# Two-block sequence model with linear, recurrent, local and cross attention

A Trainium2 kernel in raw Bass, and a series of changes to it. Each change is traced through the code, then its result is given.

The kernel keeps 1024 tokens of width 1024 in `resid` and passes them through normalisation, projections, gated mixing, feed-forward, recurrent and attention stages. Each engine is wrapped in a `Queue` whose calls wait for the marks in `after`, wait for the queue's own previous instruction when `chain` holds, and then add one to that engine's `done` semaphore. Weights arrive through four panel slots loaded from the SP queue, and matmuls rotate over eight PSUM banks; `pr.free` records which marks release a slot, bank or buffer. `repeat` emits a hardware loop with a barrier before and after it, carries marks from one trip to the next, and scales semaphore counts by the increments of one trip.

## The inputs

The reference program's inputs, by name, type and shape:

~~~text
x: float32 [1, 1024, 1024]
c: float32 [1, 1024]
ln0_g: float32 [1024]
ln0_b: float32 [1024]
w_ada: float32 [1, 1024, 6144]
b_ada: float32 [1, 6144]
w_in: float32 [1, 1024, 3608]
dn_conv: float32 [1, 4, 1536]
dn_a_log: float32 [1, 4]
dn_dt_bias: float32 [1, 4]
dn_norm_g: float32 [1, 128]
gla_w_gate2: float32 [1, 16, 256]
gla_b_gate: float32 [1, 256]
gla_norm_g: float32 [1, 128]
w_o: float32 [1, 1024, 1024]
ln1_g: float32 [1, 1024]
ln1_b: float32 [1, 1024]
ffn_w_up: float32 [1, 1024, 5632]
ffn_conv: float32 [1, 3, 5632]
ffn_conv_b: float32 [1, 5632]
ffn_w_down: float32 [1, 2816, 1024]
ln2_g: float32 [1, 1024]
ln2_b: float32 [1, 1024]
mem_2: float32 [1, 256, 1024]
positions_2: int32 [1, 1024]
norm_mix_g_2: float32 [1, 1024]
w_in_2: float32 [1, 1024, 2560]
conv_w_2: float32 [1, 4, 512]
conv_b_2: float32 [1, 512]
rg_a_w_2: float32 [1, 2, 8, 64, 64]
rg_a_b_2: float32 [1, 2, 8, 64]
rg_x_w_2: float32 [1, 2, 8, 64, 64]
rg_x_b_2: float32 [1, 2, 8, 64]
rg_lambda_2: float32 [1, 2, 512]
w_out_2: float32 [1, 1024, 1024]
norm_cross_g_2: float32 [1, 1024]
norm_mem_g_2: float32 [1, 1024]
w_cq_2: float32 [1, 1024, 512]
w_ck_2: float32 [1, 1024, 512]
w_cv_2: float32 [1, 1024, 512]
w_co_2: float32 [1, 512, 1024]
norm_mlp_g_2: float32 [1, 1024]
w_mlp_in_2: float32 [1, 1024, 4096]
w_mlp_out_2: float32 [1, 4096, 1024]
norm_final_g_2: float32 [1024]
~~~

## The kernel

This version passes the check below. Parts that the changes do not touch are left out, as marked.

~~~python
import math
from contextlib import ExitStack, contextmanager
import concourse.bass as bass
from concourse import mybir
F32 = mybir.dt.float32
I32 = mybir.dt.int32
ALU = mybir.AluOpType
ACT = mybir.ActivationFunctionType
AX = mybir.AxisListType.X
P = 128
BANK = 512
D = 1024
KD = D // P
T = 1024
NT = T // P
HALVES = T // BANK
EPS = 1e-6
ALPHA = 2.0 ** 0.25
DN_HEADS, GLA_HEADS = 4, 4
DN_W, GLA_W, GLA_K = 512, 512, 64
O_Q, O_K, O_V, O_Z, O_A = 0, 512, 1024, 1536, 2048
O_GQ, O_GK, O_GV, O_GG, O_GR = 2056, 2312, 2568, 3080, 3592
RANK = 16
TAU = 16.0
GC = 64
NGC = T // GC
FF = 2816
NFF = FF // P
HEADS, HD = 8, 64
RADIUS = 64
MEM = 256
CROSS = 4
FF2 = 4096
NFF2 = FF2 // P
PANEL = 2048
SLOTS = 4
class Mark:
    def __init__(self, signal, count, loop, back=0):
        self.signal, self.count, self.loop, self.back = signal, count, loop, back
    def value(self, program):
        if self.loop is None:
            return self.count * self.signal.step
        per = self.loop.per(self.signal)
        if program.loop is self.loop:
            return program.loop.i * (per * self.signal.step) + (self.count - self.back * per) * self.signal.step
        return (self.count + (self.loop.n - 1) * per) * self.signal.step
class Signal:
    def __init__(self, program, name, step=1):
        self.sem = program.stack.enter_context(program.nc.semaphore(name))
        self.program, self.name, self.step, self.count = program, name, step, 0
        program.signals.append(self)
    def inc(self, ins):
        ins.then_inc(self.sem, self.step)
        self.count += 1
        return Mark(self, self.count, self.program.loop)
class Queue:
    def __init__(self, program, engine, name, chain):
        self.program, self.engine, self.name, self.chain, self.last = program, engine, name, chain, None
        self.done = Signal(program, f"{name}_done")
        self.passed = {}
    def wait(self, *marks):
        need = {}
        for m in marks:
            here = m.loop is not None and m.loop is self.program.loop
            order = (1, -m.back, m.count) if here else (0, 0, m.value(self.program))
            if m.signal.name not in need or need[m.signal.name][0] < order:
                need[m.signal.name] = (order, m)
        need = {name: m for name, (_, m) in need.items()}
        for m in need.values():
            v = m.value(self.program)
            if self.program.loop is None:
                if self.passed.get(m.signal.name, 0) >= v:
                    continue
                self.passed[m.signal.name] = v
            self.engine.wait_ge(m.signal.sem, v)
    def __call__(self, f, *args, after=(), chain=None, **kw):
        own = [self.last] if (self.chain if chain is None else chain) and self.last is not None else []
        self.wait(*after, *own)
        self.last = self.done.inc(f(*args, **kw))
        return self.last
class Loop:
    def __init__(self, program, name, n, i):
        self.program, self.name, self.n, self.i = program, name, n, i
        self.start = {s.name: s.count for s in program.signals}
    def per(self, signal):
        return self.program.plan.get(self.name, {}).get("per", {}).get(signal.name, 0)
class Program:
    def __init__(self, nc, plan, stack):
        self.nc, self.plan, self.stack = nc, plan, stack
        self.signals, self.loop, self.free, self.new_plan = [], None, {}, {}
        self.pe = Queue(self, nc.tensor, "pe", False)
        self.v = Queue(self, nc.vector, "dve", True)
        self.a = Queue(self, nc.scalar, "act", True)
        self.g = Queue(self, nc.gpsimd, "pool", True)
        self.sp = Queue(self, nc.sync, "sp", False)
        self.engines = [self.pe, self.v, self.a, self.g]
    def barrier(self):
        marks = [Mark(q.done, q.done.count, None) for q in self.engines if q.done.count]
        for q in self.engines:
            q.wait(*marks)
            q.last = None
    @contextmanager
    def repeat(self, name, n):
        self.barrier()
        carried = self.plan.get(name, {}).get("free", {})
        for key in carried:
            if key.startswith("slot"):
                self.sp.wait(*self.free.get(key, ()))
        before = dict(self.free)
        with self.nc.Fori(0, n) as i:
            loop = Loop(self, name, n, i)
            self.loop = loop
            by_name = {s.name: s for s in self.signals}
            for key, marks in carried.items():
                self.free[key] = [Mark(by_name[s], loop.start[s] + k, loop, 1) for s, k in marks]
            for q in self.engines:
                q.last = self.free.get(f"last_{q.name}", [None])[0]
            yield i
            for q in self.engines:
                if q.last is not None:
                    self.free[f"last_{q.name}"] = [q.last]
            per = {s.name: s.count - loop.start.get(s.name, 0) for s in self.signals}
            free = {key: [(m.signal.name, m.count - loop.start[m.signal.name]) for m in marks]
                    for key, marks in self.free.items()
                    if any(m.loop is loop and not m.back for m in marks) and marks is not before.get(key)}
            self.new_plan[name] = {"per": per, "free": free}
            self.loop = None
        for s in self.signals:
            if s.name in loop.start:
                s.count = loop.start[s.name] + n * per[s.name]
        for q in self.engines + [self.sp]:
            q.passed = {}
            q.last = None
        self.barrier()
def build(nc, dram, plan):
    with ExitStack() as stack:
        program = Program(nc, plan, stack)
        emit(nc, program, stack, dram)
        return program.new_plan
def softplus(x, out, one, A, V, act, dve, after):
    V(dve.tensor_scalar, out[:], x[:], 0.0, None, ALU.max)
    m = V(dve.scalar_tensor_tensor, x[:], out[:], -2.0, x[:], ALU.mult, ALU.add)
    A(act.activation, x[:], x[:], ACT.Exp, after=[m])
    m = A(act.activation, x[:], x[:], ACT.Ln, bias=one[:], scale=1.0)
    return V(dve.tensor_tensor, out[:], out[:], x[:], ALU.add, after=[m])
def emit(nc, pr, stack, dram):
    PE, V, A, G, SP = pr.pe, pr.v, pr.a, pr.g, pr.sp
# ... lines 148 to 150 left out
    def sb(name, shape, dt=F32, where=None):
        times[name] = times.get(name, 0) + 1
        name = name if times[name] == 1 else f"{name}_{times[name]}"
        return (where or stack).enter_context(nc.sbuf_tensor(name, shape, dt))
    def spread(ap, axis, n):
        a = ap.unsqueeze(axis)
        shape = list(a.shape)
        shape[axis] = n
        return a.broadcast_to(shape)
    def loads(name):
        return Signal(pr, f"{name}_loaded", 16)
    vectors_loaded = loads("vectors")
    banks = [stack.enter_context(nc.psum_tensor(f"bank{n}", [P, BANK], F32)) for n in range(8)]
    turn = [0]
    def bank():
        n = turn[0] % 8
        turn[0] += 1
        PE.wait(*pr.free.get(f"bank{n}", ()))
        return n, banks[n]
    def emptied(n, *marks):
        pr.free[f"bank{n}"] = list(marks)
    panels = [sb(f"panel{n}", [P, PANEL]) for n in range(SLOTS)]
    arrived = [Signal(pr, f"panel{n}_arrived", 16) for n in range(SLOTS)]
    slot_turn = [0]
    def load_panel(*sources):
        n = slot_turn[0] % SLOTS
        slot_turn[0] += 1
        SP.wait(*pr.free.get(f"slot{n}", ()))
        a, b, c = sources[0].shape[1], len(sources), sources[0].shape[2]
        view = panels[n][:, 0:a * b * c].rearrange("p (a b c) -> p a b c", a=a, b=b)
        for g, src in enumerate(sources):
            mark = arrived[n].inc(nc.sync.dma_start(view[:, :, g, :], src))
        return n, view.rearrange("p a b c -> p a (b c)"), mark
    def used(n, mark):
        pr.free[f"slot{n}"] = [mark]
    def rows_of(w, r0, nr, c0, ncol):
        return w[bass.ds(r0, nr) if not isinstance(r0, int) else slice(r0, r0 + nr),
                 bass.ds(c0, ncol) if not isinstance(c0, int) else slice(c0, c0 + ncol)].rearrange(
                     "(k p) c -> p k c", p=P)
    def dump(name, ap):
        if name in debug:
            pr.barrier()
            SP.wait(*[Mark(q.done, q.done.count, None) for q in pr.engines if q.done.count])
            m = loads("dump_" + name).inc(nc.sync.dma_start(debug[name], ap))
            for q in pr.engines:
                q.wait(m)
    ident = sb("ident", [P, P])
# ... lines 198 to 223 left out
    for name, ap in vectors:
# ... lines 225 to 231 left out
        while done < n:
            tile, row = divmod(at + done, P)
            take = min(n - done, P - row)
            m_vec = vectors_loaded.inc(nc.sync.dma_start(vec_rows[row:row + take, tile, :], flat[done:done + take, :]))
            done += take
    def col(name, n=0, count=1):
        return cols[:, first_col[name] + n:first_col[name] + n + count]
    PE.wait(m_vec, G.last)
    for n in range(n_vt):
# ... lines 241 to 247 left out
    ft = sb("ft", [P, KD, T])
    def rsqrt(out, in_, bias_tile, scale, after=()):
        A(act.activation, out, in_, ACT.Ln, bias=bias_tile, scale=scale, after=after)
        return A(act.activation, out, out, ACT.Exp, scale=-0.5)
    eps_col = sb("eps_col", [P, 1])
    V(dve.memset, eps_col[:], EPS)
    eps_q = sb("eps_q", [P, 1])
    V(dve.memset, eps_q[:], EPS * P)
    stats = sb("stats", [P, 2, 6])
    moments = sb("moments", [P, 2])
    held = sb("held", [P, 1])
    rstd = sb("rstd", [P, 1])
    def to_features(src, dst, tok0, n_tok, scale, bias, after):
        for q in range(KD // 4):
            b, ps = bank()
            PE.wait(*after)
            for k in range(4):
                m = te.transpose(ps[:, k * P:k * P + n_tok], src[0:n_tok, (4 * q + k) * P:(4 * q + k + 1) * P],
                                 ident[0:n_tok, 0:n_tok])
            m = PE.done.inc(m)
            ends = []
            for k in range(4):
                kk = 4 * q + k
                o = dst[:, kk, bass.ds(tok0, n_tok)]
                if q == 0:
                    e = V(dve.tensor_scalar, o, ps[:, k * P:k * P + n_tok], scale(kk),
                          bias(kk) if bias else None, ALU.mult, ALU.add if bias else ALU.bypass,
                          after=[m], chain=False)
                elif bias:
                    e = A(act.activation, o, ps[:, k * P:k * P + n_tok], ACT.Identity, scale=scale(kk),
                          bias=bias(kk), after=[m], chain=False)
                else:
                    e = A(act.activation, o, ps[:, k * P:k * P + n_tok], ACT.Copy, scale=scale(kk), after=[m],
                          chain=False)
                ends.append(e)
            emptied(b, ends[-1])
        pr.free["xhat"] = [m]
        return ends[-1]
    def rms_heads(ps, m, tmp, out, gain):
        flat = tmp[:].rearrange("p a b -> p (a b)")
        m = A(act.activation, flat, ps[:], ACT.Square, after=[m, *pr.free.get("sq", ())])
        b, ps2 = bank()
        m = PE(te.matmul, ps2[:], ones[:], flat, start=True, stop=True, after=[m])
        A(act.activation, flat, ps2[:], ACT.Ln, bias=eps_col[:], scale=1.0 / P, after=[m])
        emptied(b, A.last)
        m = A(act.activation, flat, flat, ACT.Exp, scale=-0.5)
        m = V(dve.scalar_tensor_tensor, out, ps[:].rearrange("p (h c) -> p h c", h=4), gain, tmp[:], ALU.mult,
              ALU.mult, after=[m])
        pr.free["sq"] = [m]
        return m
    def layer_norm_tile(x, row_g, row_b, after=()):
        for n in range(2):
            V(dve.bn_stats, stats[:, n, :], x[:, n * BANK:(n + 1) * BANK], after=after)
        V(dve.memset, held[:], 0.0)
        V(dve.bn_aggr, moments[:], stats[:].rearrange("p a b -> p (a b)"), chain=False)
        m = rsqrt(rstd[:], moments[:, 1:2], eps_col[:], 1.0, after=[V.last])
        n = V(dve.tensor_scalar, xhat[:], x, moments[:, 0:1], rstd[:], ALU.subtract, ALU.mult,
              after=[m, *pr.free.get("xhat", ())])
        V(dve.tensor_tensor, x, xhat[:], row_g, ALU.mult)
        V(dve.tensor_tensor, x, x, row_b, ALU.add)
        return n
    square, xhat, norm_rows = None, None, None
    @contextmanager
    def norm_space():
        nonlocal square, xhat, norm_rows
        pr.barrier()
        with ExitStack() as ph:
            norm_rows = sb("norm_rows", [P, 2, D], where=ph)
            xhat = sb("xhat", [P, D], where=ph)
            square = sb("square", [P, D], where=ph)
            yield ph
            pr.barrier()
    def rms_norm_tile(x, out, after=()):
        A(act.activation, square[:], x, ACT.Square, accum_out=moments[:, 0:1], after=after)
        m = rsqrt(rstd[:], moments[:, 0:1], eps_col[:], 1.0 / D, after=pr.free.get("rstd", ()))
        m = V(dve.tensor_scalar, out, x, rstd[:], None, ALU.mult, after=[m, *pr.free.get("xhat", ())])
        pr.free["rstd"] = [m]
        return m
    b1 = ExitStack()
    gate_row = sb("gate_row", [P, 2, D])
    in_scale = sb("in_scale", [P, 2, KD])
    in_bias = sb("in_bias", [P, 2, KD])
    mod_row = sb("mod_row", [P, 6, D], where=b1)
    with ExitStack() as ph:
        cond = sb("cond", [P, KD], where=ph)
        cond_b = sb("cond_b", [P, KD, P], where=ph)
        A(act.activation, cond[:], col("c", 0, KD), ACT.Silu, after=[cols_ready])
# ... lines 335 to 340 left out
        with pr.repeat("ada", 6) as i:
            for n in range(2):
                b, ps = bank()
                for h in range(2):
                    s, w, m = load_panel(rows_of(w_ada, 0, D, i * D + (2 * n + h) * 256, 256))
                    PE.wait(m)
                    for k in range(KD):
                        mm = te.matmul(ps[:, h * 256:(h + 1) * 256], cond_b[:, k, :], w[:, k, :],
                                       start=(k == 0), stop=(k == KD - 1))
                    mm = PE.done.inc(mm)
                    used(s, mm)
                o = mod_row[:, bass.ds(i, 1), n * BANK:(n + 1) * BANK].rearrange("p a b -> p (a b)")
                emptied(b, V(dve.tensor_tensor, o, ps[:], o, ALU.add, after=[mm]))
    dump("mod", mod_row[0:1, :, :].rearrange("p a b -> p (a b)"))
    SH_A, SC_A, GT_A, SH_F, SC_F, GT_F = range(6)
# ... lines 356 to 371 left out
    def load_norm_rows(g, b=None):
        SP.wait(*[Mark(q.done, q.done.count, None) for q in (V, A) if q.done.count])
        sig = loads(f"rows_{g}")
        m = sig.inc(nc.sync.dma_start(norm_rows[:, 0, :], vector_of(g).partition_broadcast(P)))
        if b:
            m = sig.inc(nc.sync.dma_start(norm_rows[:, 1, :], vector_of(b).partition_broadcast(P)))
        return m
    def vector_of(name):
        v = dram[name]
        return v[0] if len(v.shape) == 2 else v
    nsp = norm_space()
    nsp.__enter__()
# ... lines 384 to 393 left out
    def project(w, c0, n_cols, done, width=None):
        for base in range(0, n_cols, 256):
            n_here = min(256, n_cols - base)
            s, wt, m = load_panel(rows_of(w, 0, D, c0 + base, n_here))
            PE.wait(m)
            for c in range(0, n_here, P):
                cw = min(P, n_here - c)
                for h in range(HALVES):
                    b, ps = bank()
                    for k in range(KD):
                        mm = te.matmul(ps[0:cw, :], wt[:, k, c:c + cw], ft[:, k, h * BANK:(h + 1) * BANK],
                                       start=(k == 0), stop=(k == KD - 1))
                    mm = PE.done.inc(mm)
                    emptied(b, done((base + c) // P, h, ps[0:cw, :], mm))
            used(s, mm)
    def project_tokens(src, n_k, w, r0, take):
        for h in range(2):
            parts = [load_panel(rows_of(w, r0 + 4 * P * n, 4 * P, h * BANK, BANK)) for n in range(n_k // 4)]
            PE.wait(*[m for _, _, m in parts])
            for n in range(NT):
                b, ps = bank()
                for k in range(n_k):
                    m = te.matmul(ps[:], src(k, n), parts[k // 4][1][:, k % 4, :], start=(k == 0),
                                  stop=(k == n_k - 1))
                m = PE.done.inc(m)
                emptied(b, take(h, n, ps, m))
            for s, _, _ in parts:
                used(s, m)
# ... lines 422 to 434 left out
    def causal_conv(buf, n, w, n_taps, bias=None, conv=conv):
        lead = 3 - (n_taps - 1)
        V(dve.tensor_scalar, conv[n][:], buf[:, lead:lead + T], w(0), bias, ALU.mult,
          ALU.add if bias is not None else ALU.bypass, after=pr.free.get(f"conv{n}", ()))
        for j in range(1, n_taps):
            V(dve.scalar_tensor_tensor, conv[n][:], buf[:, lead + j:lead + j + T], w(j), conv[n][:], ALU.mult,
              ALU.add)
        return V.last
# ... lines 443 to 445 left out
        def done(c, h, ps, m):
            n = c % 2
            m = A(act.copy, pre[n][:, 3 + h * BANK:3 + (h + 1) * BANK], ps,
                  after=[m, *(pr.free.get(f"pre{n}", ()) if h == 0 else ())], chain=False)
            if h == HALVES - 1:
                V.wait(m)
                r = causal_conv(pre[n], n, lambda j: tap_now[:, c, j:j + 1], 4)
                pr.free[f"pre{n}"] = [r]
                pr.free[f"conv{n}"] = [A(act.activation, dst(c), conv[n][:], ACT.Silu, after=[r], chain=False)]
            return m
# ... lines 456 to 465 left out
    with ExitStack() as ph:
# ... lines 467 to 470 left out
        one = sb("one_col", [P, 1], where=ph)
        SP.wait(Mark(V.done, V.done.count, None), Mark(A.done, A.done.count, None))
        sig = loads("ab")
        sig.inc(nc.sync.dma_start(w_ab[:], rows_of(w_in, 0, D, O_A, 8)))
# ... lines 475 to 494 left out
    SCALE_Q = DN_W // DN_HEADS
    dn = ExitStack()
    H4 = DN_HEADS
    def four(name):
        return sb(name, [P, H4, P], where=dn)
    def words(t):
        return t[:].rearrange("p a b -> p (a b)")
# ... lines 502 to 525 left out
    V(dve.memset, state[:], 0.0)
    def per_head(ps, lhs, rhs_of, after, start=True, stop=True):
        PE.wait(*after)
        for h in range(H4):
            m = te.matmul(ps[:, h * P:(h + 1) * P], lhs(h), rhs_of(h), start=start, stop=stop)
        return PE.done.inc(m)
# ... lines 532 to 652 left out
    def gqk_done(c, h, ps, m):
        return A(act.mul, g_qk[:, c, h * BANK:(h + 1) * BANK], ps, GLA_K ** -0.5 if c < 2 else 1.0, after=[m],
                 chain=False)
# ... lines 656 to 667 left out
    with ExitStack() as ph:
# ... lines 669 to 674 left out
        one = sb("one_col2", [P, 1], where=ph)
        SP.wait(Mark(V.done, V.done.count, None), Mark(A.done, A.done.count, None))
        sig = loads("gate")
        sig.inc(nc.sync.dma_start(w_r[:], rows_of(w_in, 0, D, O_GR, RANK)))
# ... lines 679 to 712 left out
    def gls(name, shape):
        return sb(name, shape, where=gl)
# ... lines 715 to 728 left out
    with pr.repeat("gla", NT) as i:
# ... lines 730 to 741 left out
        for h in range(GLA_HEADS):
            m = te.matmul(ps[:, h * P:(h + 1) * P], k_inv[:, h, :], g_qk[:, h // 2, tok], start=True, stop=True)
        m = PE.done.inc(m)
        pr.free["k_inv"] = [m]
# ... lines 746 to 754 left out
        for c in range(2):
            rows = slice(c * GC, (c + 1) * GC)
            m_kt = A(act.copy, kd_tok[rows, c, :, :], ps[rows, 0:2 * P].rearrange("p (a b) -> p a b", a=2),
                     after=[m, *pr.free.get("kd_tok", ())])
        emptied(b0, m_kt)
# ... lines 760 to 763 left out
        for c in range(2):
            PE.wait(*pr.free.get("st_g", ()))
            for h in range(GLA_HEADS):
                m = te.matmul(ps[:, h * P + c * GC:h * P + (c + 1) * GC], st_g[:, h, :],
                              g_qk[:, h // 2, bass.ds(i * P + c * GC, GC)], start=False, stop=(h == 3 and c == 1))
            m_o = PE.done.inc(m)
            b1_, ps1 = bank()
            PE.wait(m_kt)
            for p in range(2):
                m = te.matmul(ps1[:, p * 2 * P:(p + 1) * 2 * P], kd_tok[:, c, p, :], v_t[:, p * 2 * P:(p + 1) * 2 * P],
                              start=True, stop=True)
            m = PE.done.inc(m)
            for h in range(GLA_HEADS):
                rows = slice((h % 2) * GLA_K, (h % 2 + 1) * GLA_K)
                V(dve.scalar_tensor_tensor, st_g[rows, h, :], st_g[rows, h, :], gl_t[rows, h // 2, c:c + 1],
                  ps1[rows, h * P:(h + 1) * P], ALU.mult, ALU.add, after=[m, m_o, m_gl], chain=True)
            emptied(b1_, V.last)
            pr.free["st_g"] = [V.last]
# ... lines 782 to 786 left out
    with ExitStack() as ph:
        gate = [sb(f"gate{n}", [P, BANK], where=ph) for n in range(2)]
        with pr.repeat("gates", 2) as i:
            def gate_done(c, h, ps, m):
                n = h % 2
                m = A(act.activation, gate[n][:], ps, ACT.Silu, after=[m, *pr.free.get(f"gate{n}", ())], chain=False)
                o = mixed[:, bass.ds(i * 4 + c, 1), h * BANK:(h + 1) * BANK].rearrange("p a b -> p (a b)")
                pr.free[f"gate{n}"] = [V(dve.tensor_tensor, o, o, gate[n][:], ALU.mult, after=[m], chain=False)]
                return m
            project(w_in, i * (O_GG - O_Z) + O_Z, 512, gate_done)
        dump("o_mix", mixed[:])
        def residual(h, n, ps, m):
            g = gate[n % 2]
            r = resid[:, n, h * BANK:(h + 1) * BANK]
            e = V(dve.tensor_tensor, g[:], ps[:], gate_row[:, 0, h * BANK:(h + 1) * BANK], ALU.mult, after=[m])
            V(dve.scalar_tensor_tensor, r, r, ALPHA, g[:], ALU.mult, ALU.add)
            return e
        project_tokens(lambda k, n: mixed[:, k, n * P:(n + 1) * P], 8, dram["w_o"][0], 0, residual)
        pr.barrier()
    mixed_space.close()
    with norm_space():
        m_rows = load_norm_rows("ln1_g", "ln1_b")
        V.wait(m_rows)
        with pr.repeat("norm1", NT) as i:
            x = resid[:, bass.ds(i, 1), :].rearrange("p a b -> p (a b)")
            m = layer_norm_tile(x, norm_rows[:, 0, :], norm_rows[:, 1, :])
            to_features(xhat, ft, i * P, P, lambda k: in_scale[:, 1, k:k + 1], lambda k: in_bias[:, 1, k:k + 1], [m])
    dump("x1", resid[:])
    dump("h1", ft[:])
    with ExitStack() as ph:
# ... lines 817 to 830 left out
        def project_down(n_units, hidden, w, row_of, acc):
            for u in range(n_units):
                s, wt, m = load_panel(rows_of(w, row_of(u), P, 0, D))
                PE.wait(m, *hidden[u][1])
                for n in range(NT):
                    for h in range(2):
                        b, ps = bank()
                        m = PE(te.matmul, ps[:], hidden[u][0][:, n * P:(n + 1) * P],
                               wt[:, 0, h * BANK:(h + 1) * BANK], start=True, stop=True)
                        o = acc[:, n, h * BANK:(h + 1) * BANK]
                        emptied(b, V(dve.tensor_tensor, o, o, ps[:], ALU.add, after=[m], chain=False))
                used(s, m)
                pr.free[f"hid{u}"] = [m]
        with pr.repeat("ffn", NFF // 2) as i:
            m_taps = V(dve.tensor_copy, tap_now[:], taps[:, :, bass.ds(i * 2, 2), :])
            hidden = []
            for u in range(2):
                s, wt, m = load_panel(*[rows_of(w_up, 0, D, (i * 2 + u) * P + g * FF, P) for g in range(2)])
                PE.wait(m)
                for g in range(2):
                    for h in range(HALVES):
# ... lines 852 to 855 left out
                        mm = PE.done.inc(mm)
                        m = A(act.copy, pre[g][:, 3 + h * BANK:3 + (h + 1) * BANK], ps[:],
                              after=[mm, *(pr.free.get(f"pre{g}", ()) if h == 0 else ())], chain=False)
                        emptied(b, m)
                    V.wait(m, *pr.free.get(f"fconv{g}", ()))
# ... lines 861 to 888 left out
    with ExitStack() as ph:
        def rg(name, shape):
            return sb(name, shape, where=ph)
# ... lines 892 to 922 left out
        with pr.repeat("rglru", 4) as i:
# ... lines 924 to 953 left out
            for z in range(2):
                for ty, dst in ((0, ra), (1, ri)):
                    for h in range(HALVES):
                        hs = slice(h * BANK, (h + 1) * BANK)
                        b, ps = bank()
                        mm = PE(te.matmul, ps[:], gw_now[:, ty * 2 + z, :], uc[:, hs], start=True, stop=True)
                        m = A(act.activation, dst[:, hs], ps[:], ACT.Sigmoid,
                              bias=par[:, 5 + ty * 2 + z:6 + ty * 2 + z],
# ... lines 962 to 974 left out
                if z == 0:
                    V(dve.tensor_tensor_scan, h_f[:], a_[:], th[:], 0.0, ALU.mult, ALU.add)
                else:
                    V(dve.tensor_tensor_scan, ri[:, ::-1], a_[:, ::-1], th[:, ::-1], 0.0, ALU.mult, ALU.add)
                pr.free["th"] = [V.last]
# ... lines 980 to 987 left out
    with ExitStack() as ph:
# ... lines 989 to 993 left out
        turns_i = pos_i
        SP.wait(Mark(V.done, V.done.count, None), Mark(A.done, A.done.count, None), Mark(PE.done, PE.done.count, None))
        sig = loads("positions")
        sig.inc(nc.sync.dma_start(inv_freq[:], dram["inv_freq"]))
# ... lines 998 to 1007 left out
            V(dve.scalar_tensor_tensor, out[:], turns[:], -C1, ang[:], ALU.mult, ALU.add)
            V(dve.scalar_tensor_tensor, out[:], turns[:], -C2, out[:], ALU.mult, ALU.add)
            V(dve.scalar_tensor_tensor, out[:], turns[:], -C3, out[:], ALU.mult, ALU.add)
            V(dve.tensor_scalar, out[:], out[:], quarter * 2 * math.pi, math.pi, ALU.add, ALU.min)
            m = V(dve.tensor_scalar, out[:], out[:], -math.pi, None, ALU.max)
            A(act.activation, out[:], out[:], ACT.Sin, after=[m])
        for q in (0, 2):
            V(dve.tensor_scalar, sin[32 * q:32 * q + 32, :], sin[32 * q:32 * q + 32, :], -1.0, None, ALU.mult,
              after=[A.last])
        V.wait(A.last, V.last)
        def rope_into(dst):
            def done(c, h, ps, m):
                n = h % 2
                hs = slice(h * BANK, (h + 1) * BANK)
                V(dve.tensor_tensor, t_cos[n][:], ps, cos[:, hs], ALU.mult, after=[m, *pr.free.get(f"rope{n}", ())],
                  chain=False)
                for q in range(4):
                    o, i_ = 32 * q, 32 * (q ^ 1)
                    e = V(dve.tensor_tensor, t_sin[n][o:o + 32, :], ps[i_:i_ + 32, :], sin[o:o + 32, hs], ALU.mult,
                          chain=False)
                pr.free[f"rope{n}"] = [G(pool.tensor_tensor, dst[:, c, hs], t_cos[n][:], t_sin[n][:], ALU.add,
                                         after=[e])]
                return e
            return done
        project(w_in2, 0, 512, rope_into(mix2))
        project(w_in2, 512, 512, rope_into(k_feat))
        pr.barrier()
    halves = [load_panel(rows_of(w_in2, 4 * P * n, 4 * P, 1024, 512)) for n in range(2)]
    PE.wait(*[m for _, _, m in halves])
    for n in range(NT):
# ... lines 1038 to 1043 left out
    for s, _, _ in halves:
        used(s, m)
    dump("rq", mix2[:, 0:4, :])
    dump("rk", k_feat[:])
    pr.barrier()
    SPAN = 2 * T - P
# ... lines 1050 to 1076 left out
    def softmax_rows(s, n_keys, st, after):
        V(dve.tensor_reduce, st[:, 0:1], s[:, 0:n_keys], AX, ALU.max, after=after)
        m = V(dve.tensor_scalar, st[:, 1:2], st[:, 0:1], -1.0, None, ALU.mult)
        m = A(act.activation, s[:, 0:n_keys], s[:, 0:n_keys], ACT.Exp, bias=st[:, 1:2], accum_out=st[:, 2:3],
              after=[m])
        V(dve.reciprocal, st[:, 3:4], st[:, 2:3], after=[m])
        return V(dve.tensor_scalar, s[:, 0:n_keys], s[:, 0:n_keys], st[:, 3:4], None, ALU.mult)
# ... lines 1084 to 1126 left out
        def weigh(half):
            b, ps = bank()
            PE.wait(*[m for u in range(half * 8, half * 8 + 8) for m in transposed[u]])
            for k in range(NT):
                for hb in range(2):
                    m = te.matmul(ps[:], v_pad[:, k, hb, :], p_t[:, k, hb, :], start=(k == 0 and hb == 0),
                                  stop=(k == NT - 1 and hb == 1))
            m = PE.done.inc(m)
            pr.free["p_t"] = pr.free["v_pad"] = [m]
            emptied(b, A(act.copy, mix2[:, bass.ds(i, 1), half * BANK:(half + 1) * BANK].rearrange("p a b -> p (a b)"),
                         ps[:], after=[m], chain=False))
# ... lines 1138 to 1147 left out
    def add_residual(h, n, ps, m):
        r = resid[:, n, h * BANK:(h + 1) * BANK]
        return V(dve.tensor_tensor, r, r, ps[:], ALU.add, after=[m], chain=False)
    project_tokens(lambda k, n: mix2[:, k, n * P:(n + 1) * P], 8, dram["w_out_2"][0], 0, add_residual)
    dump("x3", resid[:])
    def norm_features(name, gain):
        with norm_space():
            with pr.repeat(name, NT) as i:
                m = rms_norm_tile(resid[:, bass.ds(i, 1), :].rearrange("p a b -> p (a b)"), xhat[:])
                to_features(xhat, ft, i * P, P, lambda k: col(gain, k), None, [m])
    norm_features("norm_cross", "norm_cross_g")
    with ExitStack() as ph:
# ... lines 1160 to 1162 left out
        with norm_space() as nph:
            mem_t = sb("mem_t", [P, MEM // P, D], where=nph)
            SP.wait(Mark(V.done, V.done.count, None), Mark(A.done, A.done.count, None),
                    Mark(PE.done, PE.done.count, None))
            m_mem = loads("mem").inc(nc.sync.dma_start(mem_t[:], dram["mem_2"][0].rearrange("(n p) d -> p n d", p=P)))
# ... lines 1168 to 1170 left out
        for base in range(2):
            s, wt, m = load_panel(rows_of(dram["w_ck_2"][0], 0, D, base * 256, 256))
            PE.wait(m)
            for c in range(2):
# ... lines 1175 to 1178 left out
                m = PE.done.inc(m)
                emptied(b, A(act.copy, k_mem[:, base * 2 + c, :], ps[:, 0:MEM], after=[m], chain=False))
            used(s, m)
        halves = [load_panel(rows_of(dram["w_cv_2"][0], 4 * P * n, 4 * P, 0, 512)) for n in range(2)]
        PE.wait(*[m for _, _, m in halves])
        for n in range(MEM // P):
# ... lines 1185 to 1190 left out
        for s, _, _ in halves:
            used(s, m)
        def q_done(c, h, ps, m):
            return A(act.copy, mix2[:, c, h * BANK:(h + 1) * BANK], ps, after=[m], chain=False)
        project(dram["w_cq_2"][0], 0, 512, q_done)
        q_h = sb("q_h", [P, T], where=ph)
# ... lines 1197 to 1201 left out
        with pr.repeat("cross", CROSS) as i:
            m_q = A(act.copy, q_h[:], mix2[:, bass.ds(i, 1), :].rearrange("p a b -> p (a b)"),
                    after=pr.free.get("q_h", ()))
            G(pool.tensor_copy, k_h[:], k_mem[:, bass.ds(i, 1), :].rearrange("p a b -> p (a b)"),
# ... lines 1206 to 1208 left out
            def c_score(n):
                s = scores[n % 2]
                b, ps = bank()
                m = PE(te.matmul, ps[:, 0:MEM], q_h[:, n * P:(n + 1) * P], k_h[:], start=True, stop=True,
                       after=[m_q, m_kv])
                m = A(act.mul, s[:], ps[:, 0:MEM], float(P) ** -0.5,
                      after=[m, *pr.free.get(f"c_scores{n % 2}", ())])
                emptied(b, m)
                ready[n] = softmax_rows(s, MEM, row_stat[:, n % 2, :], [m])
            def c_turn(n):
                b, ps = bank()
                PE.wait(ready[n])
                for k in range(2):
                    m = te.transpose(ps[:, k * P:(k + 1) * P], scores[n % 2][:, k * P:(k + 1) * P], ident[:])
                m = PE.done.inc(m)
                pr.free[f"c_scores{n % 2}"] = [m]
                e = V(dve.tensor_copy, p_tc[:, :, (n % 4) * P:(n % 4 + 1) * P],
                      ps[:, 0:2 * P].rearrange("p (a b) -> p a b", a=2), after=[m, *pr.free.get("p_tc", ())],
                      chain=False)
                emptied(b, e)
                transposed[n] = e
            def c_weigh(half):
                b, ps = bank()
                PE.wait(*[transposed[half * 4 + n] for n in range(4)])
                for k in range(2):
                    m = te.matmul(ps[:], v_h[:, k, :], p_tc[:, k, :], start=(k == 0), stop=(k == 1))
                m = PE.done.inc(m)
                pr.free["p_tc"] = [m]
                emptied(b, V(dve.tensor_scalar,
                             mix2[:, bass.ds(i, 1), half * BANK:(half + 1) * BANK].rearrange("p a b -> p (a b)"),
                             ps[:], 1.0, None, ALU.mult, after=[m], chain=False))
                pr.free["q_h"] = [m]
            c_score(0)
            for n in range(NT):
                if n < NT - 1:
                    c_score(n + 1)
                c_turn(n)
                if n == 3:
                    c_weigh(0)
            c_weigh(1)
        project_tokens(lambda k, n: mix2[:, k, n * P:(n + 1) * P], 4, dram["w_co_2"][0], 0, add_residual)
        pr.barrier()
    dump("x4", resid[:])
    norm_features("norm_mlp", "norm_mlp_g")
    w_mi, w_mo = dram["w_mlp_in_2"][0], dram["w_mlp_out_2"][0]
    with ExitStack() as ph:
        hid = [sb(f"mlp_hid{n}", [P, T], where=ph) for n in range(4)]
        with pr.repeat("mlp", NFF2 // 4) as i:
            for u in range(2):
                s, wt, m = load_panel(rows_of(w_mi, 0, D, i * 4 * P + u * 2 * P, 2 * P))
                PE.wait(m)
                ms = []
                for c in range(2):
                    hb = hid[u * 2 + c]
                    for h in range(HALVES):
# ... lines 1264 to 1271 left out
                        emptied(b, m)
                        ms.append(G(pool.tensor_tensor, hb[:, hs], hb[:, hs], hb[:, hs], ALU.mult, after=[m],
                                    chain=False))
                used(s, mm)
                s2, wd, m2 = load_panel(rows_of(w_mo, i * 4 * P + u * 2 * P, 2 * P, 0, D))
                if u == 0:
                    first = (s2, wd, m2, ms)
            for u, (s2, wd, m2, ms) in enumerate((first, (s2, wd, m2, ms))):
                PE.wait(m2, *ms)
                for n in range(NT):
                    for h in range(2):
                        b, ps = bank()
                        for c in range(2):
                            m = te.matmul(ps[:], hid[u * 2 + c][:, n * P:(n + 1) * P],
                                          wd[:, c, h * BANK:(h + 1) * BANK], start=(c == 0), stop=(c == 1))
                        m = PE.done.inc(m)
                        emptied(b, add_residual(h, n, ps, m))
                used(s2, m)
                pr.free[f"mhid{u}"] = [m]
    with norm_space() as nph:
        out_t = [sb(f"out_t{n}", [P, D], where=nph) for n in range(2)]
        stored = [Signal(pr, f"out{n}_stored", 16) for n in range(2)]
        m_rows = load_norm_rows("norm_final_g_2")
        V.wait(m_rows)
        dst = dram["out"][0].rearrange("(n p) d -> n p d", p=P)
        with pr.repeat("final", NT // 2) as i:
            for n in range(2):
                rms_norm_tile(resid[:, bass.ds(i * 2 + n, 1), :].rearrange("p a b -> p (a b)"), xhat[:])
                m = V(dve.tensor_tensor, out_t[n][:], xhat[:], norm_rows[:, 0, :], ALU.mult,
                      after=pr.free.get(f"out_t{n}", ()))
                SP.wait(m)
                pr.free[f"out_t{n}"] = [stored[n].inc(nc.sync.dma_start(
                    dst[bass.ds(i * 2 + n, 1)].rearrange("a p d -> p (a d)"), out_t[n][:]))]
        for s in stored:
            SP.wait(Mark(s, s.count, None))
def rotary_frequencies(np):
    half = HD // 2
    freq = np.float32(10000.0) ** (-np.arange(half, dtype=np.float32) / np.float32(half))
    return np.tile(freq.astype(np.float32), P // half)[:, None]
def kernel(**inputs):
    import numpy as np
    import concourse.bacc as bacc
    from concourse.bass_utils import run_bass_kernel_spmd
    arrays = {f"in_{name}": np.ascontiguousarray(a) for name, a in inputs.items()}
    arrays["in_inv_freq"] = rotary_frequencies(np)
    def declare(nc):
        dram = {name[3:]: nc.dram_tensor(name, a.shape, mybir.dt.from_np(a.dtype), kind="ExternalInput").ap()
                for name, a in arrays.items()}
        dram["out"] = nc.dram_tensor("out", (1, T, D), F32, kind="ExternalOutput").ap()
        return dram
    def fresh():
        return bacc.Bacc("TRN2", target_bir_lowering=False, num_devices=1)
# ... lines 1324 to 1330 left out
~~~

## The check

Each version is built for the chip and then run in the instruction-level simulator with its race detector on. The run must end, and the outputs must be finite and agree with the reference within bounds. A version can fail by a data race (a PSUM bank conflict among them), a semaphore race, a deadlock, NaN or inf, wrong values, a read of memory that it has not written, or a refusal by the build. The simulator fills memory that was never written with NaN and refuses most reads of bytes that still belong to an earlier tile.

## Change 1, to the kernel above

~~~diff
--- before.py
+++ after.py
@@ -61,8 +61,8 @@
     def wait(self, *marks):
         need = {}
         for m in marks:
-            here = m.loop is not None and m.loop is self.program.loop
-            order = (1, -m.back, m.count) if here else (0, 0, m.value(self.program))
+            here = m.loop is self.program.loop
+            order = (here, -m.back if here else 0, m.count)
             if m.signal.name not in need or need[m.signal.name][0] < order:
                 need[m.signal.name] = (order, m)
         need = {name: m for name, (_, m) in need.items()}
@@ -255,7 +255,6 @@
     V(dve.memset, eps_q[:], EPS * P)
     stats = sb("stats", [P, 2, 6])
     moments = sb("moments", [P, 2])
-    held = sb("held", [P, 1])
     rstd = sb("rstd", [P, 1])
     def to_features(src, dst, tok0, n_tok, scale, bias, after):
         for q in range(KD // 4):
@@ -298,8 +297,7 @@
     def layer_norm_tile(x, row_g, row_b, after=()):
         for n in range(2):
             V(dve.bn_stats, stats[:, n, :], x[:, n * BANK:(n + 1) * BANK], after=after)
-        V(dve.memset, held[:], 0.0)
-        V(dve.bn_aggr, moments[:], stats[:].rearrange("p a b -> p (a b)"), chain=False)
+        V(dve.bn_aggr, moments[:], stats[:].rearrange("p a b -> p (a b)"))
         m = rsqrt(rstd[:], moments[:, 1:2], eps_col[:], 1.0, after=[V.last])
         n = V(dve.tensor_scalar, xhat[:], x, moments[:, 0:1], rstd[:], ALU.subtract, ALU.mult,
               after=[m, *pr.free.get("xhat", ())])
@@ -319,10 +317,8 @@
             pr.barrier()
     def rms_norm_tile(x, out, after=()):
         A(act.activation, square[:], x, ACT.Square, accum_out=moments[:, 0:1], after=after)
-        m = rsqrt(rstd[:], moments[:, 0:1], eps_col[:], 1.0 / D, after=pr.free.get("rstd", ()))
-        m = V(dve.tensor_scalar, out, x, rstd[:], None, ALU.mult, after=[m, *pr.free.get("xhat", ())])
-        pr.free["rstd"] = [m]
-        return m
+        m = rsqrt(rstd[:], moments[:, 0:1], eps_col[:], 1.0 / D)
+        return V(dve.tensor_scalar, out, x, rstd[:], None, ALU.mult, after=[m, *pr.free.get("xhat", ())])
     b1 = ExitStack()
     gate_row = sb("gate_row", [P, 2, D])
     in_scale = sb("in_scale", [P, 2, KD])
@@ -1014,7 +1010,7 @@
         for q in (0, 2):
             V(dve.tensor_scalar, sin[32 * q:32 * q + 32, :], sin[32 * q:32 * q + 32, :], -1.0, None, ALU.mult,
               after=[A.last])
-        V.wait(A.last, V.last)
+        V.wait(A.last)
         def rope_into(dst):
             def done(c, h, ps, m):
                 n = h % 2
@@ -1234,9 +1230,9 @@
                     m = te.matmul(ps[:], v_h[:, k, :], p_tc[:, k, :], start=(k == 0), stop=(k == 1))
                 m = PE.done.inc(m)
                 pr.free["p_tc"] = [m]
-                emptied(b, V(dve.tensor_scalar,
+                emptied(b, A(act.copy,
                              mix2[:, bass.ds(i, 1), half * BANK:(half + 1) * BANK].rearrange("p a b -> p (a b)"),
-                             ps[:], 1.0, None, ALU.mult, after=[m], chain=False))
+                             ps[:], after=[m], chain=True))
                 pr.free["q_h"] = [m]
             c_score(0)
             for n in range(NT):
~~~

The change rewrites mark ordering in `Queue.wait`, drops `held`, chains `bn_aggr`, removes the `rstd` marks from `rms_norm_tile`, drops `V.last` before `rope_into`, and moves the `c_weigh` copy to ScalarE. Two things are to be checked: whether every ScalarE write of `rstd` follows VectorE's previous read of it, and whether both sign-flip writes of `sin` complete before `rope_into` reads them.

`rms_norm_tile` now writes `rstd` with two ScalarE instructions, `Ln` and `Exp`, which wait only on the ScalarE chain; VectorE's `tensor_scalar` reads it. In `norm_features`, `to_features` runs `PE.wait(*after)` on that read, and its second group, made of ScalarE copies, waits for those transposes, so the next trip's `Ln` follows. `final` calls no `to_features`: `Ln` for `n` = 1 may overwrite `rstd` during the read for `n` = 0. That fault sits in the program's last loop.

The rope block runs earlier. Its flips write `sin[0:32]` and `sin[64:96]` and bring `dve_done` to N and N+1. The second, being chained, waits for N. `V.wait(A.last)` concerns ScalarE only, and every multiply in `done` has `chain=False`. At `q` = 2 the multiply into `t_sin` reads `sin[64:96]` with N+1 never waited for.

By the Trainium skill's model of held VectorE instructions the intervening `t_cos` multiply, whose output starts in another quadrant, waits on a chip for the flip, so a chip is not harmed; the race detector still finds no wait.

Verdict: it fails with a data race.

Result: the version failed with a data race.

~~~text
RaceCondition: Single-core race (core 0)
READ(sin) without proper synchronization with prior op WRITE(sin) which is DVE instruction #1468, but this READ is only synchronized with DVE instructions through #1467.
Prior Instruction I-4893 : DVE TensorScalarPtr wait:S[dve_done]>=1467 out=[dt.float32@sin_set+65536:[[1024, 32], [1, 1024]]] in=[dt.float32@sin_set+65536:[[1024, 32], [1, 1024]], -1] op0=AluOpType.mult reverse0=False op1=AluOpType.bypass reverse1=False apply_transpose=False is_tensor_scalar_addr=False is_scalar_tensor_tensor=False is_tensor_tensor_scan=False negate_second_output=False  update:S[dve_done]++1
[cut]
~~~

## Change 2, to the kernel above

~~~diff
--- before.py
+++ after.py
@@ -255,7 +255,6 @@
     V(dve.memset, eps_q[:], EPS * P)
     stats = sb("stats", [P, 2, 6])
     moments = sb("moments", [P, 2])
-    held = sb("held", [P, 1])
     rstd = sb("rstd", [P, 1])
     def to_features(src, dst, tok0, n_tok, scale, bias, after):
         for q in range(KD // 4):
@@ -298,8 +297,7 @@
     def layer_norm_tile(x, row_g, row_b, after=()):
         for n in range(2):
             V(dve.bn_stats, stats[:, n, :], x[:, n * BANK:(n + 1) * BANK], after=after)
-        V(dve.memset, held[:], 0.0)
-        V(dve.bn_aggr, moments[:], stats[:].rearrange("p a b -> p (a b)"), chain=False)
+        V(dve.bn_aggr, moments[:], stats[:].rearrange("p a b -> p (a b)"))
         m = rsqrt(rstd[:], moments[:, 1:2], eps_col[:], 1.0, after=[V.last])
         n = V(dve.tensor_scalar, xhat[:], x, moments[:, 0:1], rstd[:], ALU.subtract, ALU.mult,
               after=[m, *pr.free.get("xhat", ())])
@@ -319,10 +317,8 @@
             pr.barrier()
     def rms_norm_tile(x, out, after=()):
         A(act.activation, square[:], x, ACT.Square, accum_out=moments[:, 0:1], after=after)
-        m = rsqrt(rstd[:], moments[:, 0:1], eps_col[:], 1.0 / D, after=pr.free.get("rstd", ()))
-        m = V(dve.tensor_scalar, out, x, rstd[:], None, ALU.mult, after=[m, *pr.free.get("xhat", ())])
-        pr.free["rstd"] = [m]
-        return m
+        m = rsqrt(rstd[:], moments[:, 0:1], eps_col[:], 1.0 / D)
+        return V(dve.tensor_scalar, out, x, rstd[:], None, ALU.mult, after=[m, *pr.free.get("xhat", ())])
     b1 = ExitStack()
     gate_row = sb("gate_row", [P, 2, D])
     in_scale = sb("in_scale", [P, 2, KD])
@@ -1234,9 +1230,9 @@
                     m = te.matmul(ps[:], v_h[:, k, :], p_tc[:, k, :], start=(k == 0), stop=(k == 1))
                 m = PE.done.inc(m)
                 pr.free["p_tc"] = [m]
-                emptied(b, V(dve.tensor_scalar,
+                emptied(b, A(act.copy,
                              mix2[:, bass.ds(i, 1), half * BANK:(half + 1) * BANK].rearrange("p a b -> p (a b)"),
-                             ps[:], 1.0, None, ALU.mult, after=[m], chain=False))
+                             ps[:], after=[m], chain=True))
                 pr.free["q_h"] = [m]
             c_score(0)
             for n in range(NT):
~~~

The change drops `held` and its memset, chains `bn_aggr`, removes the `rstd` marks from `rms_norm_tile`, and evacuates the `c_weigh` bank with a chained ScalarE copy. Two things are to be checked: whether `bn_aggr` starts only after both `bn_stats` writes to `stats` complete, and whether each ScalarE write of `rstd`, including in the `final` loop, follows VectorE's read of the previous value.

The VectorE queue is built with `chain` True. The second `bn_stats` waits for the first one's `dve_done` count, and `bn_aggr`, now without `chain=False`, waits for the second one's. Both parts of `stats` are written when it starts, and `V.last` handed to `rsqrt` is its own mark. The first place holds.

`rstd` is written by `Ln` and `Exp` on ScalarE and read by VectorE's `tensor_scalar`. In `norm_features` ScalarE's copies in `to_features` wait for transposes that followed `PE.wait(*after)` on that read, so the next `Ln` comes after it.

`final` has no `to_features`. In the first trip `Exp` for `n` = 0 completes and VectorE starts `tensor_scalar` over 1024 columns. `Square` for `n` = 1 waits only for that `Exp`, and `Ln` only for `Square`. Since the barrier before the loop no ScalarE instruction has waited on `dve_done`; the `SP.wait(m)` before the store holds SP alone. `Ln` therefore writes `rstd` with nothing ordering it after VectorE's read.

Verdict: it fails with a data race.

Result: the version failed with a data race.

~~~text
RaceCondition: Single-core race (core 0)
WRITE(rstd) without proper synchronization with prior op READ(rstd) which is DVE instruction #2560, but this WRITE is only synchronized with DVE instructions through #2559.
Prior Instruction I-8726 : DVE TensorScalarPtr out=[dt.float32@xhat_7_set:[[1024, 128], [1, 1024]]] in=[dt.float32@resid_set:R[DVE_tmp_8733][[8192, 128], [1, 1024]], dt.float32@rstd_set:[[1, 128], [1, 1]]] op0=AluOpType.mult reverse0=False op1=AluOpType.bypass reverse1=False apply_transpose=False is_tensor_scalar_addr=False is_scalar_tensor_tensor=False is_tensor_tensor_scan=False negate_second_output=False  update:S[dve_done]++1
[cut]
~~~

## Change 3, to the kernel above

~~~diff
--- before.py
+++ after.py
@@ -298,8 +298,7 @@
     def layer_norm_tile(x, row_g, row_b, after=()):
         for n in range(2):
             V(dve.bn_stats, stats[:, n, :], x[:, n * BANK:(n + 1) * BANK], after=after)
-        V(dve.memset, held[:], 0.0)
-        V(dve.bn_aggr, moments[:], stats[:].rearrange("p a b -> p (a b)"), chain=False)
+        V(dve.bn_aggr, moments[:], stats[:].rearrange("p a b -> p (a b)"))
         m = rsqrt(rstd[:], moments[:, 1:2], eps_col[:], 1.0, after=[V.last])
         n = V(dve.tensor_scalar, xhat[:], x, moments[:, 0:1], rstd[:], ALU.subtract, ALU.mult,
               after=[m, *pr.free.get("xhat", ())])
~~~

The change removes the memset of `held` from `layer_norm_tile` and lets `bn_aggr` take the VectorE queue's default chain wait. Two things are to be checked: whether `bn_aggr` waits until both `bn_stats` writes to `stats` have completed, and whether the `V.last` mark passed to `rsqrt` still stands for the completed write of `moments`.

`self.v = Queue(self, nc.vector, "dve", True)` makes VectorE calls chain unless told otherwise. The first `bn_stats` fills `stats[:, 0, :]`; the second fills `stats[:, 1, :]` and waits for the first. `bn_aggr` has no `chain` argument left, so `own` is the second one's mark and its `dve_done` wait covers both writes. The memset had only carried that wait; `held` has no reader.

`V.last` is evaluated after the `bn_aggr` call returns, when `self.last` is that instruction's mark. `Ln` waits for it before reading `moments[:, 1:2]`. Each trip now adds one `dve_done` fewer, and `per` is counted as `s.count - loop.start.get(s.name, 0)`, so `Mark.value` scales with it.

Across the eight trips of `norm1`, the carried `last_dve` mark makes the next `bn_stats` wait for the previous trip's final VectorE instruction. The old `moments` is free too: the `tensor_scalar` into `xhat` waited for `Exp`, which was chained behind `Ln`, and the next `bn_aggr` follows that `tensor_scalar`.

Verdict: it passes the check.

Result: the version passed the check.

## Change 4, on top of change 3

~~~diff
--- before.py
+++ after.py
@@ -255,7 +255,6 @@
     V(dve.memset, eps_q[:], EPS * P)
     stats = sb("stats", [P, 2, 6])
     moments = sb("moments", [P, 2])
-    held = sb("held", [P, 1])
     rstd = sb("rstd", [P, 1])
     def to_features(src, dst, tok0, n_tok, scale, bias, after):
         for q in range(KD // 4):
@@ -794,6 +793,19 @@
                 return m
             project(w_in, i * (O_GG - O_Z) + O_Z, 512, gate_done)
         dump("o_mix", mixed[:])
+        def project_tokens(src, n_k, w, r0, take):
+            for h in range(2):
+                parts = [load_panel(rows_of(w, r0 + 4 * P * n, 4 * P, h * BANK, BANK)) for n in range(n_k // 4)]
+                PE.wait(*[m for _, _, m in parts])
+                for n in range(NT):
+                    b, ps = bank()
+                    for k in range(n_k):
+                        m = te.matmul(ps[:], src(k, n), parts[k // 4][1][:, k % 4, :], start=(k == 0),
+                                      stop=(k == n_k - 1))
+                    m = PE.done.inc(m)
+                    emptied(b, take(h, n, ps, m))
+                for s, _, _ in parts:
+                    used(s, m)
         def residual(h, n, ps, m):
             g = gate[n % 2]
             r = resid[:, n, h * BANK:(h + 1) * BANK]
@@ -1233,9 +1245,9 @@
                     m = te.matmul(ps[:], v_h[:, k, :], p_tc[:, k, :], start=(k == 0), stop=(k == 1))
                 m = PE.done.inc(m)
                 pr.free["p_tc"] = [m]
-                emptied(b, V(dve.tensor_scalar,
+                emptied(b, A(act.copy,
                              mix2[:, bass.ds(i, 1), half * BANK:(half + 1) * BANK].rearrange("p a b -> p (a b)"),
-                             ps[:], 1.0, None, ALU.mult, after=[m], chain=False))
+                             ps[:], after=[m], chain=True))
                 pr.free["q_h"] = [m]
             c_score(0)
             for n in range(NT):
~~~

The change deletes the `held` buffer, defines `project_tokens` again inside the gates block, and evacuates the `c_weigh` bank with a chained ScalarE copy. Two things are to be checked: whether the second `project_tokens` gives every later caller the same waits and panel releases as the first, and whether the ScalarE copy into `mix2` is ordered with the bank's matmuls and its next use.

A `with` block opens no Python scope, so the inner `def project_tokens` rebinds the same local name of `emit`. Its body matches the first line for line: `PE.wait` on every part's arrival, one `PE.done.inc` per token tile, `emptied(b, take(h, n, ps, m))`, then `used(s, m)`. With `n_k` = 8 it takes two of four slots, each part filling 4 × 512 = 2048 columns, which is `PANEL`. Matmuls complete in program order, so the last `m` releases both panels. `held` had already lost its memset in the version it starts from.

In `c_weigh` two matmuls fill one bank of 512 fp32 columns, and the ScalarE copy waits for their mark `m`. Its own mark goes to `emptied`, so `bank()` makes PE wait for the copy before reusing the bank.

The copy overwrites `mix2[:, bass.ds(i, 1), ...]`, which `m_q` read earlier in the trip. That read is on the same chained ScalarE queue and is complete. `project_tokens` reads `mix2` only after the barrier that ends `repeat`.

Verdict: it passes the check.

Result: the version passed the check.

## Change 5, on top of change 3

~~~diff
--- before.py
+++ after.py
@@ -61,11 +61,9 @@
     def wait(self, *marks):
         need = {}
         for m in marks:
-            here = m.loop is not None and m.loop is self.program.loop
-            order = (1, -m.back, m.count) if here else (0, 0, m.value(self.program))
-            if m.signal.name not in need or need[m.signal.name][0] < order:
-                need[m.signal.name] = (order, m)
-        need = {name: m for name, (_, m) in need.items()}
+            key = (m.signal.name, id(m.loop), m.back)
+            if key not in need or need[key].count < m.count:
+                need[key] = m
         for m in need.values():
             v = m.value(self.program)
             if self.program.loop is None:
@@ -255,7 +253,6 @@
     V(dve.memset, eps_q[:], EPS * P)
     stats = sb("stats", [P, 2, 6])
     moments = sb("moments", [P, 2])
-    held = sb("held", [P, 1])
     rstd = sb("rstd", [P, 1])
     def to_features(src, dst, tok0, n_tok, scale, bias, after):
         for q in range(KD // 4):
@@ -318,10 +315,8 @@
             pr.barrier()
     def rms_norm_tile(x, out, after=()):
         A(act.activation, square[:], x, ACT.Square, accum_out=moments[:, 0:1], after=after)
-        m = rsqrt(rstd[:], moments[:, 0:1], eps_col[:], 1.0 / D, after=pr.free.get("rstd", ()))
-        m = V(dve.tensor_scalar, out, x, rstd[:], None, ALU.mult, after=[m, *pr.free.get("xhat", ())])
-        pr.free["rstd"] = [m]
-        return m
+        m = rsqrt(rstd[:], moments[:, 0:1], eps_col[:], 1.0 / D)
+        return V(dve.tensor_scalar, out, x, rstd[:], None, ALU.mult, after=[m, *pr.free.get("xhat", ())])
     b1 = ExitStack()
     gate_row = sb("gate_row", [P, 2, D])
     in_scale = sb("in_scale", [P, 2, KD])
@@ -1013,7 +1008,7 @@
         for q in (0, 2):
             V(dve.tensor_scalar, sin[32 * q:32 * q + 32, :], sin[32 * q:32 * q + 32, :], -1.0, None, ALU.mult,
               after=[A.last])
-        V.wait(A.last, V.last)
+        V.wait(A.last)
         def rope_into(dst):
             def done(c, h, ps, m):
                 n = h % 2
@@ -1233,9 +1228,9 @@
                     m = te.matmul(ps[:], v_h[:, k, :], p_tc[:, k, :], start=(k == 0), stop=(k == 1))
                 m = PE.done.inc(m)
                 pr.free["p_tc"] = [m]
-                emptied(b, V(dve.tensor_scalar,
+                emptied(b, A(act.copy,
                              mix2[:, bass.ds(i, 1), half * BANK:(half + 1) * BANK].rearrange("p a b -> p (a b)"),
-                             ps[:], 1.0, None, ALU.mult, after=[m], chain=False))
+                             ps[:], after=[m], chain=True))
                 pr.free["q_h"] = [m]
             c_score(0)
             for n in range(NT):
~~~

The change regroups marks in `Queue.wait`, deletes `held`, removes the `rstd` marks from `rms_norm_tile`, drops `V.last` from the wait before `rope_into`, and moves the `c_weigh` copy to ScalarE. Two things are to be checked: whether the last VectorE write of `sin` completes before `rope_into` reads it, and whether ScalarE rewrites `rstd` only after VectorE's previous read in every loop.

The two flips write `sin[0:32]` and `sin[64:96]` and take `dve_done` to N and N+1. Each waits for `A.last`; the second, being chained, also waits for N. The remaining `V.wait(A.last)` repeats a value in `passed` and emits nothing. The first call of `done` issues its multiplies with `chain=False`: the `t_cos` multiply waits on the PE mark `m`, whose matmuls never waited for the flips. At `q` = 2, `sin[o:o + 32, hs]` is `sin[64:96]`, read with only N waited for. By the Trainium skill's held-instruction model a chip delays that `t_cos` multiply until the flip finishes, since its output starts in another quadrant, so only the detector's rule is broken here.

`rstd` is written by ScalarE's `Ln` and `Exp` and read by VectorE. `to_features` orders this through PE in `norm_features`. Within the trips of `final` nothing makes ScalarE wait on `dve_done`, so `Ln` for `n` = 1 can overwrite the value read for `n` = 0. This second fault comes later, because `final` is the last loop.

Verdict: it fails with a data race.

Result: the version failed with a data race.

~~~text
RaceCondition: Single-core race (core 0)
READ(sin) without proper synchronization with prior op WRITE(sin) which is DVE instruction #1468, but this READ is only synchronized with DVE instructions through #1467.
Prior Instruction I-4909 : DVE TensorScalarPtr wait:S[dve_done]>=1467 out=[dt.float32@sin_set+65536:[[1024, 32], [1, 1024]]] in=[dt.float32@sin_set+65536:[[1024, 32], [1, 1024]], -1] op0=AluOpType.mult reverse0=False op1=AluOpType.bypass reverse1=False apply_transpose=False is_tensor_scalar_addr=False is_scalar_tensor_tensor=False is_tensor_tensor_scan=False negate_second_output=False  update:S[dve_done]++1
[cut]
~~~

## Change 6, to the kernel above

~~~diff
--- before.py
+++ after.py
@@ -1014,7 +1014,7 @@
         for q in (0, 2):
             V(dve.tensor_scalar, sin[32 * q:32 * q + 32, :], sin[32 * q:32 * q + 32, :], -1.0, None, ALU.mult,
               after=[A.last])
-        V.wait(A.last, V.last)
+        V.wait(A.last)
         def rope_into(dst):
             def done(c, h, ps, m):
                 n = h % 2
~~~

The change removes `V.last` from the VectorE wait before `rope_into`, leaving only the wait on `A.last`. Two things are to be checked: whether the ScalarE `Sin` results in `cos` and `sin` are complete before VectorE reads them, and whether both VectorE sign-flip writes of `sin` are complete before the `chain=False` multiplies into `t_sin` read those partitions.

`A(act.activation, out[:], out[:], ACT.Sin, after=[m])` is issued on the ScalarE queue, built with `chain` True, so `A.last` stands for all ScalarE work before it. Both flips have `after=[A.last]`. VectorE has thus waited for the `Sin` results already, and the remaining `V.wait(A.last)` finds its value in `passed` and emits nothing. The first place holds.

The flips write `sin[0:32]` and `sin[64:96]` and raise `dve_done` to N and N+1. The second is chained and waits for N. In the first call of `done` every VectorE multiply has `chain=False`; the PE mark `m` comes from matmuls that wait for panels and earlier bank readers, not for the flips. At `q` = 0 the multiply reads `sin[0:32]`, covered by N. At `q` = 2 it reads `sin[64:96]`, and N+1 was never waited for.

By the Trainium skill's model a VectorE instruction whose output starts in another quadrant is held until earlier ones finish. The `t_cos` multiply is such a one, so a chip is unharmed, but the race detector sees an unordered read.

Verdict: it fails with a data race.

Result: the version failed with a data race.

~~~text
RaceCondition: Single-core race (core 0)
READ(sin) without proper synchronization with prior op WRITE(sin) which is DVE instruction #1492, but this READ is only synchronized with DVE instructions through #1491.
Prior Instruction I-4899 : DVE TensorScalarPtr wait:S[dve_done]>=1491 out=[dt.float32@sin_set+65536:[[1024, 32], [1, 1024]]] in=[dt.float32@sin_set+65536:[[1024, 32], [1, 1024]], -1] op0=AluOpType.mult reverse0=False op1=AluOpType.bypass reverse1=False apply_transpose=False is_tensor_scalar_addr=False is_scalar_tensor_tensor=False is_tensor_tensor_scan=False negate_second_output=False  update:S[dve_done]++1
[cut]
~~~
